# Token-side block sums of the FFN up product: order of the steps, engine placement of two subtractions, and the start of the product schedule

A Trainium2 kernel in Tile, reviewed for correctness before it was run.

## The reference

~~~python
import jax, jax.numpy as jnp
from jax import lax
import numpy as np
D_MODEL = 1024
BATCH = 1
SEQ = 1024
DEPTH = 1
CONV_WIDTH = D_MODEL
CONV_K = 3
HEAD_DIM = 64
N_Q_HEADS = 8
N_KV_HEADS = 2
GQA_GROUP = N_Q_HEADS // N_KV_HEADS
WINDOW = 128
BLOCK = WINDOW
ROPE_THETA = 10000.0
Q_WIDTH = N_Q_HEADS * HEAD_DIM
KV_WIDTH = N_KV_HEADS * HEAD_DIM
D_FF = 2816
FFN_CONV_K = 3
EPS = 1e-5
IN_SIZES = (CONV_WIDTH, CONV_WIDTH, CONV_WIDTH, Q_WIDTH, KV_WIDTH, KV_WIDTH, D_MODEL, D_MODEL)
IN_WIDTH = sum(IN_SIZES)
IN_SPLITS = tuple(int(c) for c in np.cumsum(IN_SIZES)[:-1])
kernel_name = "hybrid_shortconv_swa_sinks_convffn"
def rmsnorm(x, w):
    xf = x.astype(jnp.float32)
    xf = xf * lax.rsqrt(jnp.mean(xf * xf, axis=-1, keepdims=True) + EPS)
    return xf.astype(x.dtype) * w
def causal_dwconv(v, w, b=None):
    k_taps = w.shape[0]
    s = v.shape[1]
    vp = jnp.pad(v, ((0, 0), (k_taps - 1, 0), (0, 0)))
    y = sum(w[i] * vp[:, i:i + s] for i in range(k_taps))
    if b is not None:
        y = y + b
    return y
def rope_tables(positions, dtype):
    inv_freq = ROPE_THETA ** (-jnp.arange(0, HEAD_DIM, 2, dtype=jnp.float32) / HEAD_DIM)
    ang = positions.astype(jnp.float32)[..., None] * inv_freq
    return jnp.cos(ang)[:, :, None, :].astype(dtype), jnp.sin(ang)[:, :, None, :].astype(dtype)
def apply_rope(x, cos, sin):
    x1, x2 = jnp.split(x, 2, axis=-1)
    return jnp.concatenate([x1 * cos - x2 * sin, x2 * cos + x1 * sin], axis=-1)
def sliding_window_attention(q, k, v, sinks):
    b, s = q.shape[:2]
    nb = s // BLOCK
    qb = q.reshape(b, nb, BLOCK, N_KV_HEADS, GQA_GROUP, HEAD_DIM)
    def with_prev(t):
        tb = t.reshape(b, nb, BLOCK, N_KV_HEADS, HEAD_DIM)
        prev = jnp.pad(tb[:, :-1], ((0, 0), (1, 0), (0, 0), (0, 0), (0, 0)))
        return jnp.concatenate([prev, tb], axis=2)
    kk, vv = with_prev(k), with_prev(v)
    scale = HEAD_DIM ** -0.5
    scores = jnp.einsum('bnqhgd,bnkhd->bnhgqk', qb, kk).astype(jnp.float32) * scale
    q_pos = jnp.arange(BLOCK)[:, None] + BLOCK
    k_pos = jnp.arange(2 * BLOCK)[None, :]
    rel = q_pos - k_pos
    band = (rel >= 0) & (rel < WINDOW)
    not_pad = (jnp.arange(nb)[:, None, None] > 0) | (k_pos[None] >= BLOCK)
    valid = band[None] & not_pad
    scores = jnp.where(valid[None, :, None, None], scores, -jnp.inf)
    sink = sinks.astype(jnp.float32).reshape(N_KV_HEADS, GQA_GROUP)[None, None, :, :, None, None]
    m = jnp.maximum(jnp.max(scores, axis=-1, keepdims=True), sink)
    p = jnp.exp(scores - m)
    denom = jnp.sum(p, axis=-1, keepdims=True) + jnp.exp(sink - m)
    probs = (p / denom).astype(v.dtype)
    out = jnp.einsum('bnhgqk,bnkhd->bnqhgd', probs, vv)
    return out.reshape(b, s, Q_WIDTH)
def setup_inputs(seed: int = 0) -> dict:
    key = jax.random.key(seed)
    ks = jax.random.split(key, 20)
    f32 = jnp.float32
    def nrm(k, shape, scale):
        return jax.random.normal(k, shape, f32) * scale
    x = jax.random.normal(ks[0], (BATCH, SEQ, D_MODEL), f32)
    positions = jnp.broadcast_to(jnp.arange(SEQ, dtype=jnp.int32), (BATCH, SEQ))
    return {
        "x": x,
        "positions": positions,
        "norm_mix_w": 1.0 + nrm(ks[1], (DEPTH, D_MODEL), 0.02),
        "w_in": nrm(ks[2], (DEPTH, D_MODEL, IN_WIDTH), D_MODEL ** -0.5),
        "b_in": nrm(ks[3], (DEPTH, IN_WIDTH), 0.02),
        "conv_mix_w": nrm(ks[4], (DEPTH, CONV_K, CONV_WIDTH), CONV_K ** -0.5),
        "w_conv_out": nrm(ks[5], (DEPTH, CONV_WIDTH, D_MODEL), CONV_WIDTH ** -0.5),
        "w_attn_out": nrm(ks[6], (DEPTH, Q_WIDTH, D_MODEL), Q_WIDTH ** -0.5),
        "b_attn_out": nrm(ks[7], (DEPTH, D_MODEL), 0.02),
        "sinks": nrm(ks[8], (DEPTH, N_Q_HEADS), 1.0),
        "w_mix_out": nrm(ks[9], (DEPTH, D_MODEL, D_MODEL), D_MODEL ** -0.5),
        "norm_ffn_w": 1.0 + nrm(ks[10], (DEPTH, D_MODEL), 0.02),
        "w_ffn_up": nrm(ks[11], (DEPTH, D_MODEL, 2 * D_FF), D_MODEL ** -0.5),
        "ffn_conv_w": nrm(ks[12], (DEPTH, FFN_CONV_K, D_FF), FFN_CONV_K ** -0.5),
        "ffn_conv_b": nrm(ks[13], (DEPTH, D_FF), 0.02),
        "w_ffn_down": nrm(ks[14], (DEPTH, D_FF, D_MODEL), D_FF ** -0.5),
        "norm_final_w": 1.0 + nrm(ks[15], (D_MODEL,), 0.02),
    }
def reference(x, positions, norm_mix_w, w_in, b_in, conv_mix_w, w_conv_out, w_attn_out,
              b_attn_out, sinks, w_mix_out, norm_ffn_w, w_ffn_up, ffn_conv_w, ffn_conv_b,
              w_ffn_down, norm_final_w):
    b, s, _ = x.shape
    cos, sin = rope_tables(positions, x.dtype)
    for l in range(DEPTH):
        u = rmsnorm(x, norm_mix_w[l])
        proj = u @ w_in[l] + b_in[l]
        cb, cc, cx, q, k, v, g_conv, g_attn = jnp.split(proj, IN_SPLITS, axis=-1)
        y_conv = (cb * causal_dwconv(cc * cx, conv_mix_w[l])) @ w_conv_out[l]
        q = apply_rope(q.reshape(b, s, N_Q_HEADS, HEAD_DIM), cos, sin)
        k = apply_rope(k.reshape(b, s, N_KV_HEADS, HEAD_DIM), cos, sin)
        v = v.reshape(b, s, N_KV_HEADS, HEAD_DIM)
        y_attn = sliding_window_attention(q, k, v, sinks[l]) @ w_attn_out[l] + b_attn_out[l]
        merged = jax.nn.sigmoid(g_conv) * y_conv + jax.nn.sigmoid(g_attn) * y_attn
        x = x + merged @ w_mix_out[l]
        u = rmsnorm(x, norm_ffn_w[l])
        up, gate = jnp.split(u @ w_ffn_up[l], 2, axis=-1)
        a = causal_dwconv(up, ffn_conv_w[l], ffn_conv_b[l])
        x = x + (jax.nn.silu(a) * gate) @ w_ffn_down[l]
    return rmsnorm(x, norm_final_w)
_drawn_inputs = setup_inputs
def setup_inputs(seed=0):
    import zlib
    import numpy as np
    out = dict(_drawn_inputs(seed))
    spreads = {}
    factors = {'norm_mix_w': 2.783,
     'b_attn_out': 44.096,
     'sinks': 64.0,
     'norm_ffn_w': 12.652,
     'ffn_conv_b': 17.574,
     'norm_final_w': 8.172,
     'b_in': 3.464}
    for name, (base, spread) in spreads.items():
        noise = np.random.default_rng([zlib.crc32(name.encode()), seed]).standard_normal(out[name].shape)
        drawn = base * np.exp(spread * noise) if base else spread * noise
        out[name] = __import__('jax').numpy.asarray(drawn.astype(out[name].dtype))
    for name, factor in factors.items():
        out[name] = (out[name] * factor).astype(out[name].dtype)
    return out
~~~

## The kernel before

This version passed the check below.

Parts that the change does not touch are left out, as marked.

~~~python
from contextlib import ExitStack
import numpy as np
import concourse.bass as bass
import concourse.tile as tile
from concourse import mybir
from concourse._compat import with_exitstack
F32 = mybir.dt.float32
F32R = mybir.dt.float32r
I32 = mybir.dt.int32
AF = mybir.ActivationFunctionType
ALU = mybir.AluOpType
P = 128
D = 1024
T = 1024
KC = D // P
NT = T // P
DFF = 2816
NF = DFF // P
NG = NF // 2
HD = 64
WIN = 128
EPS = 1e-5
N_ACT = 16
N_TMP = 2
N_WARM = (16, 2, 5)
SCALE = HD ** -0.5
MAGIC = 12582912.0
TWO_PI = 6.283185307179586
NEG = -3.0e38
COL_BIN = 0
COL_CW = COL_BIN + 46
COL_BAO = COL_CW + 24
COL_FW = COL_BAO + 8
COL_FB = COL_FW + 3 * NF
COL_SINK = COL_FB + NF
N_COL = COL_SINK + 8
CST_ID = 0
CST_FREQ = 128
CST_MASK = CST_FREQ + 32
N_CST = CST_MASK + 512
U_Q, U_K, U_V = 0, 4, 5
U_C, U_X, U_B = 6, 14, 22
U_GC, U_GA = 30, 38
# ... lines 44 to 56 left out
def hybrid_kernel(ctx, tc, x, pos, cst, pcol, norms, w_in, w_ao, w_co, w_mix, w_up, w_down, out):
    nc = tc.nc
    const = ctx.enter_context(tc.tile_pool(name="const", bufs=1))
    small = ctx.enter_context(tc.tile_pool(name="small", bufs=3))
    actp = ctx.enter_context(tc.tile_pool(name="actp", bufs=N_ACT))
    tmpp = ctx.enter_context(tc.tile_pool(name="tmpp", bufs=N_TMP))
    rawp = ctx.enter_context(tc.tile_pool(name="rawp", bufs=2))
    dram = ctx.enter_context(tc.tile_pool(name="dram", bufs=1, space=bass.MemoryType.DRAM))
    psum = tc.alloc_tile_pool(name="psum", bufs=4, space=bass.MemoryType.PSUM)
    midp = tc.alloc_tile_pool(name="midp", bufs=2)
    wp = tc.alloc_tile_pool(name="wp", bufs=3)
    edge = ctx.enter_context(tc.tile_pool(name="edge", bufs=1, side="right"))
    edge.tile([P, 744], F32, name="edge")
    big = tc.alloc_tile_pool(name="big", bufs=1, side="right")
    def act(name, dt=F32, shape=(P, T)):
        return actp.tile(list(shape), dt, name=name, tag="act")
    def tmp(name, dt=F32, shape=(P, T)):
        return tmpp.tile(list(shape), dt, name=name, tag="tmp")
    def mid(name, dt=F32, shape=(P, 4, T)):
        return midp.tile(list(shape), dt, name=name, tag="mid")
    def ps(name, shape=(P, T)):
        return psum.tile(list(shape), F32, name=name, tag="mm")
    cst_sb = const.tile([P, N_CST], F32, name="cst_sb")
    pcol_sb = const.tile([P, N_COL], F32, name="pcol_sb")
    ident = cst_sb[:, CST_ID:CST_ID + P]
    masks = [cst_sb[:, CST_MASK + 256 * i:CST_MASK + 256 * (i + 1)] for i in range(2)]
    eps = const.tile([P, 1], F32, name="eps")
# ... lines 84 to 89 left out
    def load_unit(src, name):
        raw = rawp.tile([P, 1024], F32, name=f"raw_{name}", tag="raw")
        nc.sync.dma_start(raw, src)
        return raw
    def split_unit(raw, name, spare=False, eng=None):
        if spare:
            hi, lo = act(f"wh_{name}", F32R), act(f"wl_{name}", F32R)
        else:
            hl = wp.tile([P, 2, 1024], F32R, name=f"w_{name}", tag="w")
# ... lines 99 to 111 left out
    def rstd_of(sums, name):
        st = small.tile([P, 6], F32, name=f"st_{name}", tag="st")
# ... lines 114 to 123 left out
    def square_sum(xt, junk, name):
        ss = small.tile([P, 1], F32, name=f"ss_{name}", tag="ss", bufs=4)
# ... lines 126 to 151 left out
    def rope_angles():
# ... lines 153 to 166 left out
        yield v.tensor_sub(acc, f, rr)
        v = nc.gpsimd
        for a, ci in ((a2, c[0]), (a1, c[1]), (a2, c[1]), (a1, c[2])):
            yield v.tensor_scalar_mul(f, a, ci)
# ... lines 171 to 198 left out
    posi = const.tile([P, NT], I32, name="posi")
    warm = const.tile([P, 1], F32, name="warm")
    posf = const.tile([P, NT], F32, name="posf")
    u = big.tile([P, 2, KC, T], F32R, name="u1", tag="u")
# ... lines 203 to 205 left out
    zero = const.tile([P, 512], mybir.dt.bfloat16, name="zero")
# ... lines 207 to 226 left out
    with tc.manual_schedule(engines={mybir.EngineType.PE, mybir.EngineType.Activation, mybir.EngineType.DVE, mybir.EngineType.SP, mybir.EngineType.Pool}):
        nc.vector.memset(eps, EPS)
        nc.scalar.activation(warm, eps, AF.Sqrt)
        nc.gpsimd.memset(zero, 0.0)
        keep_warm(N_WARM[0])
        load_x(0)
# ... lines 233 to 249 left out
        cols_of(0, True)
        early["k"] = split_unit(raw_k, "k", eng=nc.gpsimd)
        turn_on(5)
        cols_of(1)
# ... lines 254 to 293 left out
    def rope_load(acc, col, name):
        r, sw = act(f"r_{name}"), act(f"sw_{name}")
        nc.scalar.activation(r, acc, AF.Identity, bias=pc(col))
        for b in range(4):
            o = b ^ 1
            nc.gpsimd.dma_start(sw[b * 32:(b + 1) * 32], r[o * 32:(o + 1) * 32])
        return r, sw, name
    def rope(part):
# ... lines 302 to 351 left out
    class Step:
# ... lines 353 to 364 left out
        def maxima(self):
            self.p = tmp(f"p{self.name}", F32, (P, 4, 256))
            self.st = st = small.tile([P, 5, 4], F32, name=f"sm{self.name}", tag="sm")
# ... lines 368 to 542 left out
        tok = slice(t * P, (t + 1) * P)
        for hc in range(2):
            dst = yp[:, hc * 512:(hc + 1) * 512]
            for k, (hi, lo) in enumerate(pairs):
                wh, wl = wts[k // 2][hc]
                f = slice((k % 2) * 512, (k % 2 + 1) * 512)
                mm3(dst, hi[:, tok], lo[:, tok], wh[:, f], wl[:, f], k == 0, k == len(pairs) - 1)
        return yp
    def token_weights(w, gr, name, spare=False):
        return [unit(w[gr, hc], f"{name}{gr}{hc}", spare) for hc in range(2)]
    x1 = [None] * NT
    def add_first(t, yp):
        if t % 4 == 0:
            x1m = mid(f"x1_{t // 4}")
            for i in range(4):
                x1[t + i] = x1m[:, i]
        xr = tmp(f"xr{t}")
        tc.keep_in_program_order(nc.sync.dma_start(xr, x[t * P:(t + 1) * P, :]))
        nc.vector.tensor_add(x1[t], yp, xr)
    def add_next(t, yp):
        nc.vector.tensor_add(x1[t], yp, x1[t])
    def token_group(pairs, w, gr, name, add):
        wts = [token_weights(w, gr, name)]
        for t in range(NT):
            add(t, token_tile(pairs, wts, t, f"{name}p{gr}"))
    gs = gate_conv(0)
    conv_out(3, 0)
    gs1 = gate_conv(1)
    conv_out(3, 1)
    merge(0, gs)
    merge(1, gs1)
    for j in range(2, 4):
        merge(j, gate_conv(j))
    token_group(merged[0:2], w_mix, 0, "mx", add_first)
    for j in range(4, 6):
        merge(j, gate_conv(j))
    for j in range(6, 8):
        merge(j, gate_conv(j))
    tc.keep_in_program_order(nc.scalar.activation(warm, eps, AF.Sqrt))
    token_group(merged[2:4], w_mix, 1, "mx", add_next)
    wb = norm_weights(1)
    big.release()
    blka = tc.alloc_tile_pool(name="blka", bufs=8, side="right", reuse_waits="tile")
    xsp = dram.tile([NT, P, D], F32, name="xsp")
    hsp = dram.tile([NF, P, T], F32, name="hsp")
    def blk(pool, name, dt=F32R, shape=(P, 4, 512)):
        return pool.tile(list(shape), dt, name=name, tag="blk")
    uf = {}
    bs = {}
    banks1 = []
    def bank1(name, shape=(P, 512)):
        return banks1[0].tile(list(shape), F32, name=name, tag="mm")
    def rows2(t):
        ys[t] = norm_rows(x1[t], wb, f"b{t}", tmp)
        nc.gpsimd.dma_start(xsp[t], x1[t])
    def cols2(t):
        th, cols = t // 4, slice(t % 4 * P, (t % 4 + 1) * P)
        for kh in range(2):
            if (kh, th) not in uf:
                uf[kh, th] = blk(blka, f"uf{kh}{th}", F32)
            tp = ps(f"tp_b{t}{kh}", (P, 4, P)) if t < 6 else bank1(f"tp_b{t}{kh}", (P, 4, P))
            for kc in range(4):
                nc.tensor.transpose(tp[:, kc], ys[t][:, (kh * 4 + kc) * P:(kh * 4 + kc + 1) * P], ident)
            nc.scalar.copy(uf[kh, th][:, :, cols], tp)
    def parts_of(pool, key, name):
        if key not in bs:
            bs[key] = blk(pool, f"b{name}h"), blk(pool, f"b{name}l")
        return bs[key]
    def block_parts(pool, key, src, cols, name):
        hi, lo = parts_of(pool, key, name)
        split(src, hi[:, :, cols], lo[:, :, cols])
    whole = slice(0, 512)
    wts = [token_weights(w_mix, 2, "mx", True), token_weights(w_mix, 3, "mx")]
    raws_up, parts_up, sums_up = {}, {}, {}
    where = {1: 0, 2: 1, 4: 2}
    PLAIN = 2
    def load_up(p):
        pools = (rawp, "raw") if p == 0 else (actp, "act")
        raws_up[p] = [pools[0].tile([P, 2, 512], F32, name=f"ru{p}{i}", tag=pools[1]) for i in range(2)]
        for i in range(2):
            nc.sync.dma_start(raws_up[p][i], w_up[2 * p + 1 - i])
    def block_of(p, i):
        return raws_up[p][i // 2][:, (0, 1, 1, 0)[i]]
    def sum_up(p, j, eng):
        if p not in sums_up:
            sums_up[p] = [act(f"su{p}{i}", F32, (P, 2, 512)) for i in range(2)] if p == PLAIN else blk(blka, f"su{p}", F32)
        st = sum_of(p)
        a, b = {1: (block_of(p, 3), block_of(p, 2)), 2: (st[0], block_of(p, 0)),
                3: (block_of(p, 0), block_of(p, 3)), 4: (st[1], block_of(p, 1))}[j]
        eng.tensor_add(st[j - 1], a, b)
    def sum_of(p):
        t = sums_up[p]
        return [t[i // 2][:, i % 2] if p == PLAIN else t[:, i] for i in range(4)]
    def prep_up(p, q, eng=None, step=None):
        eng = eng or nc.vector
        src = None
        if step != 1:
            for j in {6: (1, 2), 7: (3,), 3: (4,)}.get(q, ()) if p >= PLAIN else ():
                sum_up(p, j, eng)
            parts_up[p, q] = act(f"pu{p}{q}", F32R, (P, 2, 512))
        src = block_of(p, q) if p < PLAIN else block_of(p, where[q]) if q in where else sum_of(p)[{5: 0, 6: 1, 7: 2, 3: 3}[q]]
        t = parts_up[p, q]
        if step != 1:
            nc.scalar.copy(t[:, 0], src)
        if step != 0:
            nc.vector.tensor_sub(t[:, 1], src, t[:, 0].bitcast(F32))
    banks, tabs = {}, {}
    factor = {1: "11", 2: "21", 3: "22", 4: "t4", 5: "t1", 6: "t2", 7: "t3"}
    bank_of = {1: "z", 2: "z", 6: "w", 7: "x", 4: "x", 5: "y", 3: "y"}
    def bank(p, q):
        key = p, q[0] if p < PLAIN else bank_of[q]
        if key not in banks:
            banks[key] = bank1(f"p{key[1]}{p}")
        return banks[key]
    def product(p, q):
        if p < PLAIN:
            w, (bh, bl), more, done = parts_up[p, q[1]], bs[q[2]], q[1] in (1, 2), q[1] in (1, 2)
        else:
            w, (bh, bl), more, done = parts_up[p, q], bs[factor[q]], q in (2, 4, 3), True
        dst = bank(p, q)
        for kc in range(4):
            f = slice(kc * P, (kc + 1) * P)
            first, last = kc == 0 and not more, kc == 3 and done
            for i, (a, b) in enumerate(((w[:, 0, f], bh), (w[:, 0, f], bl), (w[:, 1, f], bh))):
                nc.tensor.matmul(dst, a, b[:, kc], start=first and i == 0, stop=last and i == 2, skip_group_check=p >= PLAIN and more)
    v = nc.vector
    def copy_first(p):
        tabs[p] = act(f"uv{p}", F32, (P, 2, 512)), rawp.tile([P, T], F32, name=f"ga{p}", tag="raw"), tmp(f"gt{p}")
        nc.scalar.copy(tabs[p][0][:, 0], banks[p, "z"])
    def take_v(p):
        uv = tabs[p][0]
        v.tensor_sub(uv[:, 0], banks[p, "w"], uv[:, 0])
    def take_u(p):
        uv = tabs[p][0]
        v.tensor_add(uv[:, 1], banks[p, "x"], uv[:, 0])
    def take_22(p):
        uv, a, _ = tabs[p]
        v.tensor_sub(a[:, 512:], uv[:, 1], banks[p, "y"])
    def take_21(p):
        uv, a, t = tabs[p]
        v.tensor_add(a[:, :512], banks[p, "x"], uv[:, 0])
        nc.scalar.activation(t, a, AF.Identity, bias=pc(COL_FB + p), scale=pc(COL_FW + 2 * NF + p))
    def taps(p):
        _, a, t = tabs[p]
        v.scalar_tensor_tensor(t[:, 1:], a[:, :-1], pc(COL_FW + NF + p), t[:, 1:], op0=ALU.mult, op1=ALU.add)
        v.scalar_tensor_tensor(t[:, 2:], a[:, :-2], pc(COL_FW + p), t[:, 2:], op0=ALU.mult, op1=ALU.add)
    def silu(p):
        t = tabs[p][2]
        nc.scalar.activation(t, t, AF.Silu)
    def take_12(p):
        uv = tabs[p][0]
        v.tensor_sub(uv[:, 0], banks[p, "y"], uv[:, 0])
    def gated(p):
        uv, _, t = tabs[p]
        v.tensor_mul(t[:, :512], banks[p, "z"], t[:, :512])
        v.tensor_mul(t[:, 512:], uv[:, 0], t[:, 512:])
        nc.gpsimd.dma_start(hsp[p], t)
    def plain_first(p):
        tabs[p] = None, rawp.tile([P, T], F32, name=f"ga{p}", tag="raw"), tmp(f"gt{p}")
        nc.scalar.copy(tabs[p][1][:, :512], banks[p, "x"])
    def plain_rest(p):
        _, a, t = tabs[p]
        nc.scalar.copy(a[:, 512:], banks[p, "y"])
        nc.scalar.activation(t, a, AF.Identity, bias=pc(COL_FB + p), scale=pc(COL_FW + 2 * NF + p))
    def plain_gated(p):
        t = tabs[p][2]
        v.tensor_mul(t[:, :512], banks[p, "z"], t[:, :512])
        v.tensor_mul(t[:, 512:], banks[p, "w"], t[:, 512:])
        nc.gpsimd.dma_start(hsp[p], t)
    steps_of = {1: [(1, copy_first)], 6: [(1, take_v)], 7: [(1, take_u)], 5: [(1, take_22)], 2: [],
                4: [(1, take_21), (2, taps), (3, silu)], 3: [(1, take_12), (3, gated)],
                ("x", 2, "21"): [(1, plain_first)], ("y", 2, "22"): [(1, plain_rest), (2, taps), (3, silu)],
                ("w", 1, "22"): [(3, plain_gated)]}
    for t in range(NT):
        add_next(t, token_tile(merged[4:8], wts, t, "mxp2"))
        rows2(t)
        if t > 1:
            cols2(t - 2)
        if t == 4:
            load_up(0)
        if t == 6:
            for kh, key in ((0, "11"), (1, "21")):
                block_parts(blka, key, uf[kh, 0], whole, key)
            prep_up(0, 3)
            prep_up(0, 2)
    wp.release()
    midp.release()
    psum.release()
    banks1.append(tc.alloc_tile_pool(name="psum1", bufs=8, space=bass.MemoryType.PSUM, reuse_waits="tile"))
    blkb = tc.alloc_tile_pool(name="blkb", bufs=7, reuse_waits="tile")
    def token_sums():
        b11, b12, b21, b22 = [uf[k] for k in ((0, 0), (0, 1), (1, 0), (1, 1))]
        def first(pool, key, src):
            bs[key] = [blk(pool, f"b{key}h")]
            nc.scalar.copy(bs[key][0], src)
        def second(pool, key, src):
            bs[key].append(blk(pool, f"b{key}l"))
            v.tensor_sub(bs[key][1], src, bs[key][0].bitcast(F32))
        v.tensor_sub(b11, b11, b12)
        yield first(blkb, "t1", b11)
        v.tensor_sub(b12, b12, b22)
        yield first(blkb, "t3", b12)
        yield second(blkb, "t1", b11)
        v.tensor_add(b22, b22, b11)
        yield
        yield second(blka, "t3", b12)
        yield first(blka, "t2", b22)
        yield v.tensor_sub(b21, b21, b22)
        yield second(blkb, "t2", b22)
        yield first(blka, "t4", b21)
        yield second(blkb, "t4", b21)
    sums = token_sums()
    load_up(1)
    beside = {0: lambda: (prep_up(0, 0), prep_up(0, 1), cols2(6)), 1: lambda: (prep_up(1, 3), prep_up(1, 2)),
              2: lambda: (prep_up(1, 0), prep_up(1, 1)), 3: lambda: (cols2(7), block_parts(blkb, "12", uf[0, 1], whole, "12")),
              4: lambda: (block_parts(blkb, "22", uf[1, 1], whole, "22"), load_up(2))}
    for n in range(10):
        beside[5 + n] = lambda: next(sums)
    KEEP, EARLY = 5, 3
    begun, weights_down = {}, {}
    def down_parts(c, half, early=False):
        if c not in weights_down:
            raw = act(f"rd{half}{c}")
            nc.sync.dma_start(raw.rearrange("p (h n) -> p h n", h=2), w_down[c // 2].rearrange("h p (b n) -> p b h n", b=2)[:, c % 2])
            if early:
                w = [act(f"wd{half}{c}{i}", F32R) for i in range(2)]
            else:
                t = blk(blka, f"wd{half}{c}", F32R, (P, 2, T))
                w = [t[:, 0], t[:, 1]]
            split(raw, *w)
        else:
            w = weights_down[c]
        hr = rawp.tile([P, 512], F32, name=f"hr{half}{c}", tag="raw")
        nc.sync.dma_start(hr, hsp[c, :, half * 512:(half + 1) * 512])
        h = act(f"hp{half}{c}", F32R, (P, 2, 512))
        split(hr, h[:, 0], h[:, 1])
        return h, w
    LEAD = 6
    order = [(p, q) for p in range(PLAIN) for q in (("x", 3, "11"), ("x", 2, "21"), ("z", 0, "11"), ("z", 1, "21"))]
    order += [(p, q) for i in range(2) for p in range(PLAIN) for q in ((("y", 3, "12"), ("w", 0, "12")), (("y", 2, "22"), ("w", 1, "22")))[i]]
    order += [(p, q) for p in range(PLAIN, NF) for q in (1, 6, 7, 5, 2, 4, 3)]
    with tc.manual_schedule(engines={mybir.EngineType.PE, mybir.EngineType.Activation, mybir.EngineType.DVE, mybir.EngineType.SP}):
        for n in range(len(order) + 3):
            if n < len(order):
                product(*order[n])
            for lag in (1, 2, 3):
                if 0 <= n - lag < len(order):
                    p1, q1 = order[n - lag]
                    for l, step in steps_of.get(q1, ()):
                        if l == lag:
                            step(p1)
            if n in beside:
                beside[n]()
            for step in (1, 0):
                m = n + LEAD - step
                if m < len(order) and order[m][0] >= PLAIN:
                    if order[m][1] == 7 and step == 0 and order[m][0] + 1 < NF and order[m][0] + 1 not in raws_up:
                        load_up(order[m][0] + 1)
                    prep_up(*order[m], step=step)
            m = n + LEAD - len(order)
            if m >= 0 and m % 2 == 0 and m < 2 * EARLY:
                begun[m // 2] = down_parts(m // 2, 0, True)
    wb = norm_weights(2)
    squares = act("squares")
    def down_products(yp, i, c, hc, part):
        h, w = part
        tok = slice(i * P, (i + 1) * P)
        cols = slice(hc * 512, (hc + 1) * 512)
        mm3(yp[hc], h[:, 0, tok], h[:, 1, tok], w[0][:, cols], w[1][:, cols], c == turns[0], c == turns[-1])
    def finish(t, yp, pieces, products):
        rows = slice(t * P, (t + 1) * P)
        xt, y = tmp(f"xt{t}"), act(f"y_f{t}")
        nc.sync.dma_start(xt, xsp[t])
        sums = []
        for i, cols in enumerate(pieces):
            products(cols)
            for hc in range(cols.start // 512, cols.stop // 512):
                nc.vector.tensor_add(xt[:, halves[hc]], yp[hc], xt[:, halves[hc]])
            sums.append(square_sum(xt[:, cols], squares[:, cols], f"f{t}{i}"))
            nc.vector.tensor_mul(y[:, cols], xt[:, cols], wb[:, cols])
        r = rstd_of(sums, f"f{t}")
        if t == NT - 1:
            nc.scalar.mul(y[:, halves[0]], y[:, halves[0]], r)
            nc.sync.dma_start(out[rows, halves[0]], y[:, halves[0]])
            nc.vector.tensor_scalar_mul(y[:, halves[1]], y[:, halves[1]], r)
            nc.scalar.dma_start(out[rows, halves[1]], y[:, halves[1]])
        else:
            nc.scalar.mul(y, y, r)
            nc.sync.dma_start(out[rows, :], y)
    for half in range(2):
        yps = [[bank1(f"dnp{half}{i}{hc}") for hc in range(2)] for i in range(4)]
        turns = list(range(NF)) if half == 0 else list(range(NF - KEEP, NF)) + list(range(NF - KEEP))
        for c in turns[:-KEEP]:
            part = begun.pop(c) if c in begun else down_parts(c, half)
            weights_down.pop(c, None)
            for i in range(4):
                for hc in range(2):
                    down_products(yps[i], i, c, hc, part)
        kept = [(c, down_parts(c, half)) for c in turns[-KEEP:]]
        weights_down.update({c: part[1] for c, part in kept})
        if half == 0:
            for c in turns[-KEEP:-KEEP + 2]:
                begun[c] = down_parts(c, 1)
        for i in range(4):
            last = half == 1 and i == 3
            def products(cols):
                for hc in range(cols.start // 512, cols.stop // 512):
                    for c, part in kept:
                        down_products(yps[i], i, c, hc, part)
            finish(half * 4 + i, yps[i], halves if last else [slice(0, D)], products)
    blkb.release()
    blka.release()
    banks1[0].release()
def _units_of_columns(w, starts):
    cols = np.concatenate([np.asarray(s) for s in starts])
    v = w[:, cols].reshape(KC, P, len(starts), P)
    return np.ascontiguousarray(v.transpose(2, 1, 0, 3)).reshape(len(starts), P, KC * P)
def _units_of_row_pairs(w):
    n = w.shape[0] // (2 * P)
    v = w.reshape(n, 2, P, 2, 512)
    return np.ascontiguousarray(v.transpose(0, 3, 2, 1, 4)).reshape(n, 2, P, 1024)
def _layout(x, positions, norm_mix_w, w_in, b_in, conv_mix_w, w_conv_out, w_attn_out, b_attn_out, sinks,
            w_mix_out, norm_ffn_w, w_ffn_up, ffn_conv_w, ffn_conv_b, w_ffn_down, norm_final_w):
    a = np.arange
    q0, k0 = 3 * D, 3 * D + 512
    starts = [np.concatenate([q0 + c * HD + a(HD), q0 + (4 + c) * HD + a(HD)]) for c in range(4)]
    starts += [k0 + a(P), k0 + P + a(P)]
    for base in (D, 2 * D, 0, k0 + 2 * P, k0 + 2 * P + D):
        starts += [base + j * P + a(P) for j in range(8)]
    win = _units_of_columns(w_in[0], starts)
    rows = np.concatenate([np.concatenate([c * HD + a(HD), (4 + c) * HD + a(HD)]) for c in range(4)])
    wao = w_attn_out[0][rows].reshape(4, P, 4, 2, P).transpose(2, 1, 3, 0, 4)
    ups = []
    for i in range(NF):
        ups += [i * P + a(P), DFF + i * P + a(P)]
    cols = [
        b_in[0][np.stack(starts, 1)],
        conv_mix_w[0].reshape(3 * 8, P).T,
        b_attn_out[0].reshape(8, P).T,
        ffn_conv_w[0].reshape(3 * NF, P).T,
        ffn_conv_b[0].reshape(NF, P).T,
        np.broadcast_to(sinks[0][None, :], (P, 8)),
    ]
    cst = np.zeros((P, N_CST), np.float32)
    cst[:, CST_ID:CST_ID + P] = np.eye(P, dtype=np.float32)
    q, k = a(P)[:, None], a(256)[None, :]
    cst[:, CST_MASK:CST_MASK + 256] = np.where(k <= q, 0.0, NEG)
    rel = q + P - k
    cst[:, CST_MASK + 256:CST_MASK + 512] = np.where((rel >= 0) & (rel < WIN), 0.0, NEG)
    expo = -(2.0 * a(32)) / HD
    cst[:, CST_FREQ:CST_FREQ + 32] = np.power(10000.0, expo).astype(np.float32)
    return {
        "x": x[0],
        "pos": positions.reshape(NT, P).T,
        "cst": cst,
        "pcol": np.concatenate(cols, axis=1),
        "norms": np.stack([norm_mix_w[0], norm_ffn_w[0], norm_final_w]),
        "w_in": win,
        "w_ao": wao.reshape(4, P, 1024),
        "w_co": _units_of_row_pairs(w_conv_out[0]),
        "w_mix": _units_of_row_pairs(w_mix_out[0]),
        "w_up": _units_of_columns(w_ffn_up[0], ups),
        "w_down": _units_of_row_pairs(w_ffn_down[0]),
    }
def kernel(**inputs):
    import concourse.bacc as _bacc
    from concourse.bass_utils import run_bass_kernel_spmd as _run
    laid = _layout(**{n: np.asarray(v) for n, v in inputs.items()})
    nc = _bacc.Bacc("TRN2", target_bir_lowering=False, num_devices=1)
    arrays, args = {}, []
    for name, v in laid.items():
        v = np.ascontiguousarray(v)
        arrays[f"in_{name}"] = v
        args.append(nc.dram_tensor(f"in_{name}", v.shape, mybir.dt.from_np(v.dtype), kind="ExternalInput").ap())
    args.append(nc.dram_tensor("out_0", (T, D), F32, kind="ExternalOutput").ap())
    with tile.TileContext(nc, schedule_with_timeline_sim=True) as tc:
        hybrid_kernel(tc, *args)
    r = _run(nc, [arrays], core_ids=[0])
    return np.asarray(r.results[0]["out_0"]).reshape(1, T, D)
~~~

## The change

The change shortens the preparation of the four token combinations `t1` to `t4` used by the seven-product FFN up projection. Two of the block subtractions move from the Vector engine to GpSimd. The low part of `t3` is taken directly after that of `t1`, and the subtraction into `b21` no longer has a turn of its own, so the generator needs eight turns instead of ten and the parts are ready earlier. The transposes of token tile 6 move from turn 0 to turn 1, so that the first products start with less work beside them.

~~~diff
--- before.py
+++ after.py
@@ -739,25 +739,24 @@
             bs[key].append(blk(pool, f"b{key}l"))
             v.tensor_sub(bs[key][1], src, bs[key][0].bitcast(F32))
         v.tensor_sub(b11, b11, b12)
         yield first(blkb, "t1", b11)
-        v.tensor_sub(b12, b12, b22)
+        nc.gpsimd.tensor_sub(b12, b12, b22)
         yield first(blkb, "t3", b12)
         yield second(blkb, "t1", b11)
+        yield second(blka, "t3", b12)
         v.tensor_add(b22, b22, b11)
-        yield
-        yield second(blka, "t3", b12)
+        nc.gpsimd.tensor_sub(b21, b21, b22)
         yield first(blka, "t2", b22)
-        yield v.tensor_sub(b21, b21, b22)
         yield second(blkb, "t2", b22)
         yield first(blka, "t4", b21)
         yield second(blkb, "t4", b21)
     sums = token_sums()
     load_up(1)
-    beside = {0: lambda: (prep_up(0, 0), prep_up(0, 1), cols2(6)), 1: lambda: (prep_up(1, 3), prep_up(1, 2)),
+    beside = {0: lambda: (prep_up(0, 0), prep_up(0, 1)), 1: lambda: (cols2(6), prep_up(1, 3), prep_up(1, 2)),
               2: lambda: (prep_up(1, 0), prep_up(1, 1)), 3: lambda: (cols2(7), block_parts(blkb, "12", uf[0, 1], whole, "12")),
               4: lambda: (block_parts(blkb, "22", uf[1, 1], whole, "22"), load_up(2))}
-    for n in range(10):
+    for n in range(8):
         beside[5 + n] = lambda: next(sums)
     KEEP, EARLY = 5, 3
     begun, weights_down = {}, {}
     def down_parts(c, half, early=False):
~~~

## The check

The check is the build for the chip, then a run in the instruction-level simulator with its race detector on. The run must end, and the outputs must be finite and agree with the reference within bounds. The ways it can end:

A. it passes
B. a data race: two accesses to the same memory (SBUF, PSUM or DRAM) that nothing orders, a PSUM bank conflict among them
C. a semaphore race: a wait that different increments can meet, or an increment or clear that is not ordered with a wait and can change what the wait sees
D. deadlock or hang: instructions wait on each other for ever, whether the build finds the cycle, the simulator stops, or the run times out
E. NaN or inf turns up in an output or on the way
F. wrong values: finite, but they differ from the reference by more than the check allows
G. a read of memory that was never written or still holds another tile's data, or an access out of bounds
H. the build refuses the kernel: no space, an operand or instruction that the hardware rules do not allow, or a check of the builder such as low-precision accumulation
I. the chip stops the program with an error

## The review, before the run

**Generator count.** After the change `token_sums` yields at t1h, t3h, t1l, t3l, t2h, t2l, t4h and t4l, which is eight yields. `for n in range(8)` installs eight `next(sums)` calls at turns 5 to 12, so there is no StopIteration and no part is left unmade. The first product that needs a combination is (2,6), at turn 17.

**Arithmetic.** `t1 = b11-b12`, `t3 = b12-b22`, `t2 = b22+t1` and `t4 = b21-t2` are unchanged. `b12` is rewritten after its block part (turn 3) and after `b11 -= b12`. `b22` is rewritten only after `b12 -= b22`. These are tile accesses, so the cross-engine order with GpSimd is generated. The GpSimd operands are all SBUF fp32, which is legal.

**Pool `blkb`, 7 slots.** 12h, 12l, 22h, 22l, t1h, t3h and t1l fill it. t2l and t4l reuse the "12" slots, whose last reader is product 11. t2l now sits at turn 10, so the Vector engine stalls until product 11. That product needs only `parts_up[1, 0]` (turn 2), "12" (turn 3) and a bank. This stall resolves.

**PSUM banks.** Through turn 11 there are twelve tiles for eight slots: x0, z0, x1, z1, y0, w0, y1, w1 and four transpose tiles. The transpose tiles are freed by scalar copies. Moving `cols2(6)` to turn 1 leaves the order in which these tiles are first written unchanged, since product 1 writes the bank x0 that product 0 began. `raw` and `tmp` are safe: `prep_up(0, 0)` and `prep_up(0, 1)` stay at turn 0, before `plain_first(0)` needs a raw slot.

**Pool `blka`, 8 slots: the least trusted place.** By turn 5 it holds:
- uf00 (`b11`), uf10 (`b21`), uf01 (`b12`) and uf11 (`b22`);
- 11h, 11l, 21h and 21l.

That is eight of eight. The "11" and "21" parts stay live to the end of the up product, because `factor` uses them for q=1 and q=2 of every later p. The ninth tile of the pool is t3l, first written in `second(blka, "t3", b12)` by `v.tensor_sub(bs[key][1], ...)`. One of the four uf blocks must be dead before that write.

In the old order, `v.tensor_add(b22, b22, b11)` ran first and was the last reader of `b11`. t3l then took the slot of `b11`. t2h took `b12`'s, t4h took `b22`'s and the sums of p=3 took `b21`'s.

In the new order, `yield second(blka, "t3", b12)` comes before `v.tensor_add(b22, b22, b11)`. When t3l asks for a slot:
- `b11` is still to be read by the add;
- `b12` is the source of this very instruction;
- `b22` is still to be read and written by the add;
- `b21` is still to be read by the GpSimd subtraction, which itself needs the add's result.

No slot is free, and the only one that could come free first is that of `b11`, after the add. The add is a Vector instruction behind the t3l subtraction.

The loop runs inside `tc.manual_schedule(engines={... DVE ...})`, so the scheduler may not lift the add over it. The Vector engine therefore waits for a release that its own next block-sum instruction must produce. Moving `b12 -= b22` and `b21 -= b22` to GpSimd does not help, since the add stays on `v`. `reuse_waits="tile"` does not add a slot.

The one way out would be a scheduler free to reorder Vector work. The listed engines and the hand-placed turns speak against that. The cycle should be found while the kernel is built, before any simulation.

**Chances.** A 5%, B 1%, C 1%, D 89%, E 0.5%, F 1%, G 1%, H 1%, I 0.5%.

Forecast: D

## The result

The version deadlocked.

~~~text
DeadlockException: Deadlock detected!
Tile bt3l_5675 (needed by I-5676, InstTensorTensor from kernel.py::740) is waiting for a slot of tag 'blk' of pool 'blka' (bufs=8); all of that tag's slots are held by b11h_5415, b11l_5416, b21h_5419, b21l_5420, uf00_5195, uf01_5401, uf10_5202, uf11_5408.
If the tiles on a line above must be live at the same time, raise bufs= for their tag or give some of them another tag.
  line 917, in kernel: with tile.TileContext(nc, schedule_with_timeline_sim=True) as tc:
~~~

## The repair

A later version passed the same check. Against the failing version:

~~~diff
--- before.py
+++ after.py
@@ -737,32 +737,32 @@
             nc.scalar.copy(bs[key][0], src)
         def second(pool, key, src):
             bs[key].append(blk(pool, f"b{key}l"))
             v.tensor_sub(bs[key][1], src, bs[key][0].bitcast(F32))
         v.tensor_sub(b11, b11, b12)
         yield first(blkb, "t1", b11)
         nc.gpsimd.tensor_sub(b12, b12, b22)
         yield first(blkb, "t3", b12)
         yield second(blkb, "t1", b11)
+        v.tensor_add(b22, b22, b11)
         yield second(blka, "t3", b12)
-        v.tensor_add(b22, b22, b11)
         nc.gpsimd.tensor_sub(b21, b21, b22)
         yield first(blka, "t2", b22)
         yield second(blkb, "t2", b22)
         yield first(blka, "t4", b21)
         yield second(blkb, "t4", b21)
     sums = token_sums()
     load_up(1)
     beside = {0: lambda: (prep_up(0, 0), prep_up(0, 1)), 1: lambda: (cols2(6), prep_up(1, 3), prep_up(1, 2)),
               2: lambda: (prep_up(1, 0), prep_up(1, 1)), 3: lambda: (cols2(7), block_parts(blkb, "12", uf[0, 1], whole, "12")),
               4: lambda: (block_parts(blkb, "22", uf[1, 1], whole, "22"), load_up(2))}
-    for n in range(8):
-        beside[5 + n] = lambda: next(sums)
+    for n in (5, 6, 7, 8, 9, 11, 12, 13):
+        beside[n] = lambda: next(sums)
     KEEP, EARLY = 5, 3
     begun, weights_down = {}, {}
     def down_parts(c, half, early=False):
         if c not in weights_down:
             raw = act(f"rd{half}{c}")
             nc.sync.dma_start(raw.rearrange("p (h n) -> p h n", h=2), w_down[c // 2].rearrange("h p (b n) -> p b h n", b=2)[:, c % 2])
             if early:
                 w = [act(f"wd{half}{c}{i}", F32R) for i in range(2)]
             else:
~~~

## Which parts matter

Each of these was run through the same check:

- only the part of the repair at lines 746 to 747 (from `yield second(blka, "t3", b12)`) of the failing version: passed the check
- only the part of the repair at lines 758 to 759 (from `for n in range(8):`) of the failing version: deadlocked, as before

## Why

**The fault.** In `token_sums`, `yield second(blka, "t3", b12)` was put in front of `v.tensor_add(b22, b22, b11)`. The first line needs a new slot of pool `blka`. The second line is the last use of `b11`, the tile that has to free that slot.

**Code order.** Each `next(sums)` runs up to the next yield, so the turns can be counted:
- turn 5: `b11 -= b12` and t1h;
- turn 6: `b12 -= b22` on GpSimd and t3h;
- turn 7: t1l;
- turn 8: t3l;
- turn 9: the add into `b22`, then `b21 -= b22` on GpSimd, then t2h.

The waiter is the t3l subtraction `v.tensor_sub(bs[key][1], ...)` at turn 8. The instruction that would release a holder is the add at turn 9. Both are Vector instructions, in a loop under `tc.manual_schedule` that lists DVE.

**The slots.** `blka` has `bufs=8`, and the message names eight holders:
- `b11h`, `b11l`, `b21h` and `b21l` stay live, because `factor` maps q=1 and q=2 to "11" and "21" for every p from 2 on;
- `uf00` is `b11`, still to be read by the add;
- `uf01` is `b12`, the source of the waiting subtraction itself;
- `uf11` is `b22`, still to be read and written by the add;
- `uf10` is `b21`, still to be read and written by the GpSimd subtraction, which needs the add's result.

So t3l waits for the slot of `b11`. `b11` waits for the add, and the add comes later than t3l on the same engine. The build reports `Tile bt3l_5675` waiting, with those eight tiles as holders.

**The version before.** It had the add, a bare `yield`, and then t3l. There `b11` was dead before the ninth tile was first written, so eight slots were enough.

**The repair.** The edit at lines 746 to 747, which puts the add back in front of `yield second(blka, "t3", b12)`, passed alone. It is a cure and does not merely silence the check. The last use of `b11` now precedes the write that needs its slot, with no change to the pool.

The edit at lines 758 to 759, which changes the turns to `(5, 6, 7, 8, 9, 11, 12, 13)`, deadlocked alone, as before. It changes when the calls are made but leaves their order alone, so it cannot undo the cycle. In code order it moves t2l from turn 10 to turn 11. By then product 11, the last reader of the "12" parts, has been written. With the order repaired, passing does not need it.

The passing part run also keeps the two GpSimd subtractions, `cols2(6)` at turn 1 and `range(8)`. None of these causes the deadlock.

**Not settled.** The message suggests a higher `bufs=` or another tag. A ninth `blka` slot might break the cycle too, but whether there is room is not shown (not run). How strictly `manual_schedule` holds the written order is not described above. The result and the part run agree with the order of the two Vector instructions being held. Any effect of the repair's turn numbers on speed is not shown.

## On a chip

The build stops here, so no program exists to run on a chip. The cycle is nevertheless real for this order and eight slots: the Trainium skill's page "PSUM — Partial Sum Buffer" says the VectorE queue is strict FIFO, so a Vector instruction waiting for a release behind itself would never go on. Taking the slot of `uf00` without waiting would overwrite `b11` before the add reads it, which follows from the code.

## The review in hindsight

The review was right in both letter and place. The deciding step was listing the eight `blka` tiles live at the time of t3l and asking of each one which later instruction uses it last. That list matches the holders in the message name for name. It then placed the add behind the t3l subtraction on the same engine, which closes the cycle.

It also judged that t2l at turn 10 would only stall until product 11 and that this resolves. The part run that keeps `range(8)` passed, which bears out that it resolves; the stall itself is not shown. The same run bears out the sections that cleared the GpSimd operands and the move of `cols2(6)`.

One weak spot is that the line on `raw` and `tmp` gives only the turn order and no slot count. Nothing depended on it here.

## What to carry to other kernels

When steps are reordered in a pool that is exactly full, list the live tiles at the first write of each new tile, and look for a tile whose last use stands earlier in code order. Where there is none, find what the last use of each held tile waits for: a later last use on another engine need not close a cycle, as t2l at turn 10 and product 11 show. If the only tile that can die has its last use later on the same fixed-order engine, the build deadlocks. Moving neighbouring work to another engine, or shifting the turns at which the steps are called, did not help here, where the order of those two instructions stayed the same.
